# A change to a kernel

A Trainium2 kernel in raw Bass. Each change is traced through the code before it is run; then its result is given, and at the end why.

## The inputs

From the reference program:

~~~python
D_MODEL = 1024
BATCH = 1
SEQ = 512
DEPTH = 1
CHUNK = 64
Q_BLOCK = 128
HEAD_DIM = 64
FOX_HEADS = D_MODEL // 2 // HEAD_DIM
RWKV_HEADS = D_MODEL // 2 // HEAD_DIM
FOX_WIDTH = FOX_HEADS * HEAD_DIM
RWKV_WIDTH = RWKV_HEADS * HEAD_DIM
MIX_WIDTH = FOX_WIDTH + RWKV_WIDTH
DECAY_LORA = 64
AAA_LORA = 64
GATE_LORA = 160
D_FF = ((8 * D_MODEL // 3 + 255) // 256) * 256
NORM_EPS = 1e-6
LNX_EPS = 64e-5
FOX_COLS = 3 * FOX_WIDTH + FOX_HEADS
RWKV_COLS = 3 * RWKV_WIDTH + DECAY_LORA + AAA_LORA + GATE_LORA
W_IN_COLS = FOX_COLS + RWKV_COLS
HG_HEADS = 8
HG_DK = 128
HG_DV = 128
HG_CHUNK = 64
RET_HEADS = 4
RET_DK = 256
RET_DV = 512
RET_CHUNK = 128
ROPE_BASE = 10000.0
PEER_HEADS = 8
PEER_NKEYS = 128
PEER_N_EXPERTS = PEER_NKEYS * PEER_NKEYS
PEER_QDIM = 256
PEER_HALF = PEER_QDIM // 2
PEER_TOPK = 16
PEER_BLOCK = 128
IN_WIDTH = (2 * HG_HEADS * HG_DK + 2 * HG_HEADS * HG_DV + 2 * RET_HEADS * RET_DK
            + 2 * RET_HEADS * RET_DV + 2 * D_MODEL)
def setup_inputs(seed=0):
    out = dict(first_inputs(seed))
    for name, value in second_inputs(seed + 1).items():
        if name != "x":
            out[name + "_2"] = value
    return out
def setup_inputs(seed=0):
    import zlib
    import numpy as np
    out = dict(_drawn_inputs(seed))
    spreads = {}
    factors = {'rwkv_w_up': 8.0,
     'rwkv_ln_w': 2.92,
     'rwkv_ln_b': 2.941,
     'ffn_norm_post': 3.296,
     'norm_mix_w_2': 3.634,
     'hg_norm_w_2': 22.739,
     'norm_ffn_w_2': 29.352,
     'final_norm_w_2': 7.695}
    for name, (base, spread) in spreads.items():
        noise = np.random.default_rng([zlib.crc32(name.encode()), seed]).standard_normal(out[name].shape)
        drawn = base * np.exp(spread * noise) if base else spread * noise
        out[name] = __import__('jax').numpy.asarray(drawn.astype(out[name].dtype))
    for name, factor in factors.items():
        out[name] = (out[name] * factor).astype(out[name].dtype)
    return out
~~~

## The kernel

This version passes the check below. Parts that the changes do not touch are left out, as marked.

~~~python
from contextlib import ExitStack
import numpy as np
import concourse.bass as bass
from concourse import mybir
ALU = mybir.AluOpType
ACT = mybir.ActivationFunctionType
AX = mybir.AxisListType
F32 = mybir.dt.float32
F32R = mybir.dt.float32r
U32 = mybir.dt.uint32
P = 128
T = 512
D = 1024
KD = D // P
TT = T // P
# ... lines 16 to 20 left out
KF = FF // P
HG_H, HG_D = 8, 128
RET_H, RET_DK, RET_DV = 4, 256, 512
PEER_H, PEER_K, NKEY = 8, 16, 128
# ... lines 25 to 28 left out
RING = 4
NBANK = 4
# ... lines 31 to 33 left out
N_FOX = 13
N_RW = 14
B_FOX = 0
B_RW = B_FOX + N_FOX
B_WOUT = B_RW + N_RW
B_FFN = B_WOUT + KD
B_DOWN = B_FFN + 2 * KF
B_HG = B_DOWN + 3 * KD
B_RET = B_HG + 4 * HG_H
B_MERGE = B_RET + 12 * RET_H
B_WOUT2 = B_MERGE + 5 * KD
B_PQ = B_WOUT2 + KD
B_U = B_PQ + 2 * PEER_H
B_V = B_U + NKEY
N_BLOCKS = B_V + NKEY
NU_ROUTE = 12
# ... lines 50 to 52 left out
B_S = B_U + NU_ROUTE * TT
LEAD = 2
# ... lines 55 to 65 left out
CCOL, NCST = {}, 0
# ... lines 67 to 71 left out
        self.eng, self.sem, self.n, self.loop = eng, sem, 0, 0
# ... lines 73 to 81 left out
        self.loop, self.at, self.per, self.count = it * per, self.n, per, count
# ... lines 83 to 86 left out
def build(nc, xt, par_d, cst_d, sel_d, rot_d, rmask_d, small_d, keys_d, wstream, gates_d, hidden_d, out):
    with ExitStack() as ctx:
        def sb(name, shape, dt=F32):
            return ctx.enter_context(nc.sbuf_tensor(name, shape, dt))
        def sem(name):
            return ctx.enter_context(nc.semaphore(name))
        NT = 75
        arena = sb("arena", [P, NT, T])
        base = nc.sbuf_base - NT * T * 4
        def over(name, first, tiles, dt=F32R):
# ... lines 97 to 109 left out
        ring = sb("ring", [P, RING, D])
        ring_lo = nc.alloc_sbuf_tensor_at("ring_lo", [P, RING, D], F32R, offset=nc.sbuf_base - RING * D * 4)
        ring_hi = sb("ring_hi", [P, RING, D], F32R)
        par = sb("par", [P, NPAR])
        cst = sb("cst", [P, NCST])
        bank = [ctx.enter_context(nc.psum_tensor(f"bank{b}", [P, 512], F32)) for b in range(8)]
# ... lines 116 to 119 left out
        def tile(i):
            return arena[:, i, :]
# ... lines 122 to 124 left out
        def pp(name, i=0):
            return par[:, PCOL[name] + i:PCOL[name] + i + 1]
# ... lines 127 to 146 left out
        loaded = [sem(f"loaded{r}") for r in range(RING)]
        block_used = sem("block_used")
        evac = sem("evac")
        in_x = [sem(f"in_x{i}") for i in range(4)]
        in_par, in_cst, in_small = sem("in_par"), sem("in_cst"), sem("in_small")
# ... lines 152 to 156 left out
        fc_z, fc_ln = sem("forget_z"), sem("forget_ln")
        cum_ready, exp_ready, hg_exp = sem("decays_cumulated"), sem("decays_exp"), sem("hg_chunk_decays")
# ... lines 159 to 165 stand in the diff
        xs_ready = sem("xs_ready")
        xg_hi, xg_ready = sem("gain_hi"), sem("gain_split")
        o_hi_ready, o_ready = sem("branch_hi"), sem("branch_split")
        resid_ready = sem("resid_ready")
        shifted = sem("shifted")
# ... lines 171 to 173 left out
        ft_ready, ft_out, fo_ready, fo_out = sem("fox_pT_psum"), sem("fox_pT"), sem("fox_out_psum"), sem("fox_out")
        rw_inv, rw_inv_out = sem("rwkv_inverse_roots"), sem("rwkv_roots_spread")
        rw_pe, rw_act, rw_dve = sem("rwkv_products"), sem("rwkv_act"), sem("rwkv_dve")
# ... lines 177 to 187 left out
        def xr(k):
            return xres[:, k, :]
        XS = [(xs[:, k, :], xs[:, KD + k, :]) for k in range(KD)]
# ... lines 191 to 194 left out
        TA, TB = 0, 8
        Q0, K0, VF0, VT0 = 16, 20, 24, 28
        RR, RK, RV, LAT, GL, GFT, RAW = 32, 36, 40, 44, 45, 46, 47
        DTMP = 49
        TR, TK = RR, RK
        RA, LW, RG, OF = 53, 58, 24, 62
        KKT, BON, RKR, FZ = TB, LW, 57, 53
# ... lines 202 to 204 left out
        WT, U0, UU, SH = 4, 12, 54, 50
        HS = [[40, 41, 42, 43, 44, 45, 46, 47], [48, 49, 70, 71, 72, 73, 74, 50]]
# ... lines 207 to 213 stand in the diff
        MS = [(40, 41), (42, 43), (44, 45), (46, 47), (48, 49), (70, 71), (72, 73), (16, 17)]
        GND, GNS, GNR = 40, 44, 70
# ... lines 216 to 218 left out
        RTT = dict(Q=16, K=18, VF=20, QR=24, KR=26, VT=28, AM=32, T=32, SQ=36, RT=37, R2=38, G=39, COS=43, MASK=45)
# ... lines 220 to 226 left out
        RW_PE, RW_ACT, RW_DVE = 28, 16, 12
# ... lines 228 to 234 stand in the diff
                for r in range(RING):
                    sp.wait_ge(block_used, i * RING + (r + 1 - RING))
                    sp.dma_start(ring[:, r, :], wstream[bass.ds(i * RING + r, 1)].rearrange("a p n -> (a p) n")
                                 ).then_inc(loaded[r], 16)
            for n in range(N_BLOCKS // RING * RING, N_BLOCKS):
                sp.wait_ge(block_used, n + 1 - RING)
                sp.dma_start(ring[:, n % RING, :], wstream[n]).then_inc(loaded[n % RING], 16)
            sp.wait_ge(out_ready, KD)
            sp.dma_start(out.rearrange("(k p) t -> p k t", p=P), arena[:, OUT:OUT + KD, :]).then_inc(stored, 16)
            sp.wait_ge(stored, 16)
        @block.tensor
        def _(pe):
            st = Steps(pe, pe_s)
            def ready(n, it=0, per=0):
                if n < B_S:
                    pe.wait_ge(w_split, it * per + (n + 1))
                else:
                    pe.wait_ge(u_lo, it * per + (n - B_S + 1))
            def three(out_, n, k, x, start, stop):
                wh, wl = ring_hi[:, n % RING, k * P:(k + 1) * P], ring_lo[:, n % RING, k * P:(k + 1) * P]
# ... lines 255 to 260 stand in the diff
                k = 0
                total = sum(c for _, c in blocks)
                for n, c in blocks:
                    ready(n, it, per_n)
# ... lines 265 to 269 left out
                    mm.then_inc(block_used, 1)
            def norm_sum(i, k):
                pe.wait_ge(sq_ready, KD * i + k + 1)
                mm = pe.matmul(bank[SUMS[i]][:, :], cc("ones"), tile(NORM[i][0] + k % 2), start=(k == 0), stop=(k == KD - 1),
                               skip_group_check=True)
                mm.then_inc(sq_used if k < KD - 1 else sum_ready, 1)
# ... lines 276 to 287 stand in the diff
                for k in range(KD):
                    mm = three(bank[n % 2][:, :], n, k, XS[k], k == 0, k == KD - 1)
                mm.then_inc(block_used, 1)
            q = N_FOX + N_RW
            def rw_quarter(i):
                n, part = N_FOX + 2 + i // 4, i % 4
                if part == 0:
                    pe.wait_ge(evac, n - 1)
# ... lines 296 to 298 left out
                if part == 3:
                    mm.then_inc(block_used, 1)
            for s in range(TT):
                pe.wait_ge(evac, N_FOX)
                for m in range(NPAIR):
                    tr = pe.transpose(bank[4 + s][:, m * P:(m + 1) * P], tile(VF0 + m)[:, s * P:(s + 1) * P], cc("ident"))
                tr.then_inc(vt_ready, 1)
            su = arena[:, SMALL:SMALL + 3, :]
            pe.wait_ge(in_small, 32)
            for m in range(NPAIR):
                cols = slice(m * P, (m + 1) * P)
                pe.wait_ge(rw_act, 2 if m == 0 else 1 + 3 * m)
                pe.matmul(bank[0][:, :], su[0:64, 0, cols], tile(LAT)[0:64, :], start=True, stop=True).then_inc(rw_pe, 1)
# ... lines 312 to 318 left out
            def fox_scores(u):
# ... lines 320 to 336 left out
                pe.matmul(b[:, t * P:n], maskr[:, 0, 0:P], maskr[:, 0, P:2 * P], start=False, stop=True,
                          skip_group_check=True).then_inc(fs_ready, 1)
            def fox_out(u):
# ... lines 340 to 343 left out
                    pe.wait_ge(rw_act, 15)
# ... lines 345 to 350 stand in the diff
                for s in range(t + 1):
                    tr = pe.transpose(bt[:, s * P:(s + 1) * P], tile(PR0 + u % 2)[:, s * P:(s + 1) * P], cc("ident"))
                tr.then_inc(ft_ready, 1)
# ... lines 354 to 359 stand in the diff
                for s in range(t + 1):
                    mm = pe.matmul(bo[e * HD:(e + 1) * HD, t * P:(t + 1) * P], tile(VT0 + s)[:, h * HD:(h + 1) * HD],
                                   tile(PT0 + u % 2)[:, s * P:(s + 1) * P], start=(s == 0), stop=(s == t),
                                   skip_group_check=True)
                mm.then_inc(fo_ready, 1)
            def head_sums(b, m, src):
                for t in range(TT):
                    mm = pe.matmul(bank[b][:, t * 8 + 2 * m:t * 8 + 2 * m + 2], src[:, t * P:(t + 1) * P],
                                   cc("bones").rearrange("p (e d) -> p e d", e=2)[:, :, 0], start=True, stop=True,
                                   skip_group_check=True)
# ... lines 370 to 461 left out
            shv = arena[:, SH:SH + 4, :].rearrange("p a b -> p (a b)").rearrange("p (c n) -> p c n", c=NCH)
            def head_scores(h, k):
                m, e = h // 2, h % 2
                rows = slice(e * HD, (e + 1) * HD)
                for g in range(TT):
                    cols = slice(g * P, (g + 1) * P)
# ... lines 468 to 476 stand in the diff
                    pe.wait_ge(rw_dve, base_dve + 4 * c - 1)
                    for h in range(8):
                        m, e = h // 2, h % 2
                        rows = slice(e * HD, (e + 1) * HD)
                        mm = pe.matmul(bank[6 - e][trow, m * HD:(m + 1) * HD], tile(WT + m)[rows, c * C:(c + 1) * C],
                                       shv[rows, c, m * HD:(m + 1) * HD], start=True, stop=True, skip_group_check=True)
                    mm.then_inc(rw_pe, 1)
                head_scores(c, 0)
                if c < NCH - 1:
                    pe.wait_ge(rw_dve, base_dve + 4 * c + 1)
                    for h in range(8):
# ... lines 488 to 490 left out
                        pe.matmul(dst, v4(tile(MK + m))[trow, g, rows], v4(tile(MV + m))[trow, g, rows],
                                  start=True, stop=False, skip_group_check=True)
                        mm = pe.matmul(dst, v4(tile(MB + m))[trow, g, rows], tile(UU + g)[trow, h * HD:(h + 1) * HD],
                                       start=False, stop=True, skip_group_check=True)
# ... lines 495 to 502 stand in the diff
                if e == 0 and m >= 2:
                    pe.wait_ge(rw_act, ba + m - 1)
                for g in range(TT):
                    cols = slice(g * P, (g + 1) * P)
                    pe.matmul(yb[rows, cols], v4(tile(MV + m))[:, g, rows], tile(MS[h][0])[:, cols],
                              start=True, stop=False, skip_group_check=True)
                    mm = pe.matmul(yb[rows, cols], tile(UU + g)[:, h * HD:(h + 1) * HD], tile(MS[h][1])[:, cols],
                                   start=False, stop=False, skip_group_check=True)
                    for c in (2 * g, 2 * g + 1):
                        if c:
                            mm = pe.matmul(yb[rows, c * C:(c + 1) * C], shv[rows, c, m * HD:(m + 1) * HD],
                                           tile(TR + m)[rows, c * C:(c + 1) * C], start=False, stop=(c % 2 == 1),
                                           skip_group_check=True)
# ... lines 516 to 569 left out
                    tr = pe.transpose(bank[4][:, g * P:(g + 1) * P], tile(H_["I"])[:, g * P:(g + 1) * P], cc("ident"))
# ... lines 571 to 573 left out
                    tr = pe.transpose(bank[5][:, g * P:(g + 1) * P], tile(H_["KD"])[:, g * P:(g + 1) * P], cc("ident"))
# ... lines 575 to 577 left out
                    mm = pe.matmul(bank[6][:, cols], tile(H_["KD"])[:, cols], tile(H_["QD"])[:, cols],
                                   start=True, stop=True, skip_group_check=True)
# ... lines 580 to 594 left out
                            mm = pe.matmul(bank[7][:, c * C:(c + 1) * C], H_["S"](c), tile(H_["QD"])[:, c * C:(c + 1) * C],
                                           start=False, stop=(c % 2 == 1), skip_group_check=True)
# ... lines 597 to 601 left out
            with pe.Fori(0, RET_H) as h:
# ... lines 603 to 632 left out
                for j in range(4):
# ... lines 634 to 640 left out
                    for t in range(TT):
                        for s in range(t + 1):
                            mm = pe.matmul(bank[7][:, t * P:(t + 1) * P], tile(R_["VT"] + s)[:, j * P:(j + 1) * P],
                                           tile(R_["AM"] + s)[:, (t - s) * P:(t - s + 1) * P], start=(s == 0), stop=(s == t),
                                           skip_group_check=True)
# ... lines 646 to 691 left out
            with pe.Fori(0, NTG // 2) as i:
                for b in range(2 * NU_GATES):
                    product(q + b, [(n + b, KD)], XS, i, 2 * NU_GATES, 2 * NU_GATES)
                    for u in (2 * b, 2 * b + 1):
                        pe.wait_ge(oh_dve, i * 16 + u + 1)
                        pe.wait_ge(oh_act, i * 16 + u + 1)
                        for j in range(4):
                            dst = bank[5 + u % 2][:, j * P:(j + 1) * P]
                            pe.matmul(dst, oneH[:, u % NHOT, j, :], oneB[:, u % NHOT, j, :], start=True, stop=False,
                                      skip_group_check=True)
                            mm = pe.matmul(dst, oneL[:, u % NHOT, j, :], oneB[:, u % NHOT, j, :], start=False, stop=True,
                                           skip_group_check=True)
# ... lines 704 to 731 left out
            norm_sums(6, KD)
        @block.scalar
        def _(act):
            st = Steps(act, act_s)
# ... lines 736 to 745 stand in the diff
            def norm_square(i, k, src):
                if k >= 2:
                    act.wait_ge(sq_used, (KD - 1) * i + k - 1)
                elif i:
                    act.wait_ge(root_used, i)
                A(tile(NORM[i][0] + k % 2), src(k), ACT.Square).then_inc(sq_ready, 1)
            def norm_root(i):
                act.wait_ge(sum_ready, i + 1)
                A(tile(NORM[i][0]), bank[SUMS[i]][:, :], ACT.Sqrt, scale=1.0 / D, bias=pp("eps")).then_inc(root_ready, 1)
            def norm_squares(i, src, first_wait):
                for k in range(KD):
                    first_wait(k)
                    norm_square(i, k, src)
                norm_root(i)
            def xs_hi(src, wait):
                for k in range(KD):
                    wait(k)
# ... lines 763 to 784 stand in the diff
            for s in range(TT):
                act.wait_ge(vt_ready, s + 1)
                A(tile(VT0 + s), bank[4 + s][:, :], ACT.Copy).then_inc(vt_out, 1)
            act.wait_ge(shifted, 3)
            A(tile(GL), tile(GL), ACT.Sigmoid).then_inc(rw_act, 1)
            for m in range(NPAIR):
                act.wait_ge(rw_pe, 3 * m + 1)
                A(tile(LW + m), bank[0][:, :], ACT.Sigmoid, bias=pp("w0", m)).then_inc(rw_act, 1)
                act.wait_ge(rw_pe, 3 * m + 2)
                A(tile(RA + m), bank[1][:, :], ACT.Sigmoid, bias=pp("a0", m)).then_inc(rw_act, 1)
# ... lines 795 to 805 left out
            def fox_copy(u):
# ... lines 807 to 811 left out
                A(tile(PT0 + u % 2)[:, 0:n], bank[6 + u % 2][:, 0:n], ACT.Copy).then_inc(ft_out, 1)
                if h % 2 == 1 and t == TT - 1:
                    act.wait_ge(fo_ready, u + 1)
# ... lines 815 to 825 stand in the diff
                        A(tile(DT4[m]), tile(RK + m), ACT.Square, scale=pp("k_k", m)).then_inc(rw_act, 1)
# ... lines 827 to 882 left out
            A(roots[:, 0, :], bank[4][:, 0:TT * 8], ACT.Sqrt, scale=1.0 / HD, bias=pp("ln_eps")).then_inc(rw_act, 1)
            for k in range(4):
                act.wait_ge(rw_dve, bd + 4 + k + 1)
                A(XS[4 + k][0], tile(ORW + k), ACT.Copy).then_inc(hi_ready, 1)
            for k in range(KD):
                act.wait_ge(block_used, B_WOUT + 4 * (k // 4) + 2 + k % 4 // 2 + 1)
                A(tile(MO[1] + k), bank[q % NBANK][:, :], ACT.Copy).then_inc(evac, 1)
                q += 1
# ... lines 891 to 907 stand in the diff
                norm_square(3, k, lambda k: tile(MO[3] + k))
            norm_root(3)
            norm_squares(4, xr, lambda k: act.wait_ge(resid_ready, KD + k + 1))
            H_ = HGT
            act.dma_start(arena[:, RTT["COS"]:RTT["COS"] + 2, :], rot_d).then_inc(in_rot, 16)
# ... lines 913 to 922 stand in the diff
                A(dch[:, 4, 0:NCH], ch(tile(H_["CU"]))[:, :, MID], ACT.Exp).then_inc(hg_exp, 1)
                A(tile(H_["EP"]), tile(H_["CC"]), ACT.Exp).then_inc(hg_exp, 1)
                A(tile(H_["EM"]), tile(H_["CC"]), ACT.Exp, scale=-1.0).then_inc(hg_act, 1)
                for j, dst in ((1, "I"), (2, "Q")):
                    act.wait_ge(block_used, h * 4 + B_HG + j + 1)
                    A(tile(H_[dst]), bank[(q + j) % NBANK][:, :], ACT.Copy).then_inc(evac, 1)
                act.wait_ge(hg_pe, h * 6 + 1)
# ... lines 930 to 938 stand in the diff
                A(tile(H_["RT"]), bank[6][:, :], ACT.Sqrt, scale=1.0 / HG_D, bias=pp("eps")).then_inc(hg_act, 1)
# ... lines 940 to 942 left out
            with act.Fori(0, RET_H) as h:
                for j in range(8):
                    act.wait_ge(block_used, h * 12 + B_RET + j + 1)
# ... lines 946 to 951 stand in the diff
                st.enter(h, 4, RET_H)
# ... lines 953 to 958 stand in the diff
                st.leave()
                act.wait_ge(rt_pe, h * 16 + 16)
                A(tile(R_["RT"]), bank[4][:, :], ACT.Sqrt, scale=1.0 / RET_DV, bias=pp("eps")).then_inc(rt_act, 1)
            q += 12 * RET_H
            for k in range(24):
                if k == 9:
                    act.wait_ge(rt_dve, 12 * RET_H + 1)
                A(OHL[k][0], tile(OHG + k), ACT.Copy).then_inc(o_hi_ready, 1)
            def merged_hi(k):
                act.wait_ge(mg_dve, k + 1)
# ... lines 969 to 980 stand in the diff
            merged_hi(KD - 1)
            for k in range(KD):
                act.wait_ge(block_used, B_WOUT2 + k + 1)
                A(tile(WO2 + k), bank[q % NBANK][:, :], ACT.Copy).then_inc(evac, 1)
                q += 1
# ... lines 986 to 994 stand in the diff
                    act.wait_ge(tk_pe, 4 * t + b + 1)
                    A(tile(PST + 4 * t + b), bank[4 + b][:, :], ACT.Copy).then_inc(tk_act, 1)
            def gelu(n, b, j, it=0, per=0):
                act.wait_ge(block_used, it * per + n + 1)
                act.wait_ge(hst[j % 2], it * (8 * per) + (16 * (j // 2) + 16))
                A(tile(UT + j % 2), bank[b % NBANK][:, :], ACT.Gelu_apprx_tanh).then_inc(evac, 1)
                act.wait_ge(evac, it * per + b + 1)
                act.dma_start(hidden_d[bass.ds(it * per + j, 1)].rearrange("a p n -> (a p) n"), tile(UT + j % 2)
                              ).then_inc(hst[j % 2], 16)
            for x in hst + gst:
# ... lines 1005 to 1010 stand in the diff
                        A(bestv[:, :, :], bestv[:, :, :], ACT.Exp).then_inc(tk_exp, 1)
                act.wait_ge(tk_pe, t + 17)
                A(arena[:, PTT:PTT + 3, bass.ds(t * P, P)], bank[4][:, 0:384].rearrange("p (j t) -> p j t", j=3),
                  ACT.Copy).then_inc(tk_act, 1)
            j0 = NU_ROUTE * TT
            q += j0
            def expert_hi(n, it=0, per=0):
                r = n % RING
                act.wait_ge(loaded[r], it * (4 * per) + 16 * (n // RING + 1))
# ... lines 1020 to 1026 stand in the diff
                    by_token = gbuf.rearrange("p (j t) -> p t j", t=TG)
                    act.wait_ge(gst[hb], i * 16 + 16)
                    for b in range(NU_GATES):
                        bb = NU_GATES * hb + b
                        expert_hi(B_S + bb + LEAD, i, 2 * NU_GATES)
                        gelu(B_U + j0 + bb, q + bb, j0 + bb, i, 2 * NU_GATES)
                        for u in (2 * b, 2 * b + 1):
                            act.wait_ge(oh_pe, i * 16 + (8 * hb + u + 1 + NHOT))
                            A(by_token[:, 4 * u:4 * u + 4, :], v4(bank[5 + u % 2][:, :]), ACT.Copy).then_inc(oh_act, 1)
# ... lines 1036 to 1087 left out
            for b in range(JG - LEAD):
                expert_hi(N_BLOCKS - JG + LEAD + b)
            norm_squares(6, xr, lambda k: act.wait_ge(resid_ready, 3 * KD + k + 1))
# ... lines 1091 to 1112 stand in the diff
            TSM, TTN, STT, CP = ve.tensor_scalar, ve.tensor_tensor, ve.scalar_tensor_tensor, ve.tensor_copy
            def xs_lo(u, src, k, done=None):
                ve.wait_ge(hi_ready, KD * u + k + 1)
                TTN(XS[k][1], src(k), XS[k][0].bitcast(F32), ALU.subtract).then_inc(xs_ready, 1)
            def norm_root(i):
                ve.wait_ge(root_ready, i + 1)
                ve.reciprocal(tile(NORM[i][1]), tile(NORM[i][0])).then_inc(root_used, 1)
                ve.wait_ge(root_used, i + 1)
            def norm_add(i, gain, src):
                norm_root(i)
                st.go(STT(src(0), src(0), pp(gain, 0), tile(NORM[i][1]), ALU.mult, ALU.mult))
                for k in range(KD):
# ... lines 1125 to 1127 left out
                    TTN(xr(k), xr(k), src(k), ALU.add).then_inc(resid_ready, 1)
            def norm_scale(i, gain, u, count):
                norm_root(i)
                dst = lambda k: tile(NORM[i][2] + k % 2)
                for k in range(KD + 1):
                    if k < KD:
                        if k >= 2:
                            ve.wait_ge(xs_ready, KD * u + k - 1)
                        STT(dst(k), xr(k), pp(gain, k), tile(NORM[i][1]), ALU.mult, ALU.mult).then_inc(scaled, 1)
# ... lines 1137 to 1166 stand in the diff
            st.go(CP(maskr[:, 0, P:2 * P], cc("neg")))
            st(CP(cumr[32:40, 0, :], tile(GFT)[32:40, :]))
            TTN(cumr[32:40, 1, :], tile(GFT)[32:40, :], cumr[32:40, 0, :].bitcast(F32), ALU.subtract).then_inc(fc_ready, 1)
# ... lines 1170 to 1295 left out
            for m in range(NPAIR):
                ve.wait_ge(rw_pe, bp + m + 1)
                TTN(tile(GND + m), tile(YY + m), bank[4 + m][:, :], ALU.subtract).then_inc(rw_dve, 1)
# ... lines 1299 to 1301 left out
            for m in range(NPAIR):
                st(STT(tile(GND + m), tile(GND + m), pp("ln_w", m), bank[4 + m][:, :], ALU.mult, ALU.mult))
                st(STT(tile(GND + m), tile(GND + m), pp("ln_b", m), tile(BON + m), ALU.add, ALU.add))
                TTN(tile(ORW + m), tile(GND + m), tile(RG + m), ALU.mult).then_inc(rw_dve, 1)
# ... lines 1306 to 1312 stand in the diff
                st.enter(i, 4, KF // 2)
                for j in range(2):
                    ve.wait_ge(evac, i * 4 + q + 2 * j + 2)
# ... lines 1316 to 1320 left out
                    TTN(lo, gu[:, 4 + j, :], hi.bitcast(F32), ALU.subtract).then_inc(ffn_pair, 1)
# ... lines 1322 to 1325 left out
            st(TTN(lbt[:, 1, :], par[:, PCOL["lb0"]:PCOL["lb0"] + 8], lbt[:, 0, :], ALU.subtract))
            TTN(lbt[:, 2, :], par[:, PCOL["lb1"]:PCOL["lb1"] + 8], lbt[:, 0, :], ALU.subtract).then_inc(lb_ready, 1)
            ve.wait_ge(lb_ready, 2)
            st(TTN(lbt[:, 2, :], lbt[:, 1, :], lbt[:, 2, :], ALU.add))
            st(ve.reciprocal(lbt[:, 2, :], lbt[:, 2, :]))
# ... lines 1331 to 1337 stand in the diff
                st.enter(h, 18, HG_H)
                ve.wait_ge(evac, h * 4 + q + 1)
# ... lines 1340 to 1348 left out
                st.go(TTN(tile(H_["KD"]), tile(H_["K"]), tile(H_["EM"]), ALU.mult))
# ... lines 1350 to 1387 left out
                    st.go(STT(tile(R_["T"]), x1, sc, cos, ALU.mult, ALU.mult))
                    st.go(STT(tile(R_["T"] + 1), x2, sc, sin, ALU.mult, ALU.mult))
                    st.go(STT(tile(R_["T"] + 2), x1, sc, sin, ALU.mult, ALU.mult))
                    st(STT(tile(R_["T"] + 3), x2, sc, cos, ALU.mult, ALU.mult))
                    TTN(tile(R_[dst]), tile(R_["T"]), tile(R_["T"] + 1), ALU.subtract).then_inc(rt_dve, 1)
                    TTN(tile(R_[dst] + 1), tile(R_["T"] + 2), tile(R_["T"] + 3), ALU.add).then_inc(rt_dve, 1)
# ... lines 1394 to 1421 left out
            xs_lo(4, lambda k: tile(MRG + k), KD - 1)
            for k in range(KD):
                ve.wait_ge(evac, q + 1)
                q += 1
                TTN(xr(k), xr(k), tile(WO2 + k), ALU.add).then_inc(resid_ready, 1)
# ... lines 1427 to 1433 stand in the diff
                q += 1
# ... lines 1435 to 1444 stand in the diff
                ve.wait_ge(tk_act, 4 * (t + 1))
                sc = arena[:, PST + 4 * t:PST + 4 * t + 4, :].rearrange("p a b -> p (a b)")
# ... lines 1447 to 1649 left out
~~~

## The check

Each version is built for the chip and then run in the instruction-level simulator with its race detector on. The run must end, and the outputs must be finite and agree with the reference within bounds. A version can fail by a data race, a semaphore race, a deadlock, NaN or inf, wrong values, a read of memory that it has not written, or a refusal by the build. The simulator fills memory that was never written with NaN and refuses most reads of bytes that still belong to an earlier tile. The race detector takes semaphore waits and drains, with what follows from them, as order. Queue order serves between TensorE's matmuls and transposes, except in the row-tile case below; on another engine it does not order a compute instruction's write after an earlier compute instruction's read, whatever the distance. It also counts as data races, when nothing orders them, two engines on one PSUM bank and 32-partition quadrant, reads included; two matmuls from different row tiles of one tiling mode into one bank and quadrant; and two Pool instructions in which different Q7 cores both read or both write the same 16 partitions, the cores being counted from each operand's start partition. A wait on an engine's compute instruction covers its earlier compute instructions. Most reads of SBUF or PSUM bytes last written under another tensor's name are refused, padding included.

## Change 1, to the kernel above

~~~diff
--- before.py
+++ after.py
@@ -159,7 +159,8 @@
         lb_ready = sem("lower_bound")
         tk_sub, tk_exp = sem("route_shifted"), sem("route_exp")
         w_split = sem("weights_split")
-        split_hi = sem("split_hi")
+        split_hi, dense_hi = sem("split_hi"), sem("dense_hi")
+        first_hi = sem("first_block_hi")
         u_hi, u_lo = sem("expert_hi"), sem("expert_split")
         scaled = sem("scaled")
         hi_ready = sem("hi_ready")
@@ -207,7 +208,7 @@
         ORW = 66
         SMALL, SELT = 72, 70
         PT0, PR0 = 66, 68
-        NORM = [(60, 62, 63), (66, 68, 69), (66, 68, 16), (16, 18, 19), (16, 18, 19), (16, 18, 19), (32, 34, 35)]
+        NORM = [(60, 65, None), (66, 68, 69), (66, 68, 16), (16, 18, 19), (16, 18, 19), (16, 18, 19), (32, 34, 35)]
         SUMS = [4, 4, 4, 4, 4, 4, 0]
         MO = [None, 24, None, 66]
         YY = 36
@@ -228,7 +229,7 @@
         block = ctx.enter_context(nc.Block())
         @block.sync
         def _(sp):
-            sp.wait_ge(in_x[2], 16)
+            sp.wait_ge(in_x[1], 16)
             for r in range(RING):
                 sp.dma_start(ring[:, r, :], wstream[r]).then_inc(loaded[r], 16)
             with sp.Fori(1, N_BLOCKS // RING) as i:
@@ -255,6 +256,10 @@
                 pe.matmul(out_, wh, x[0], start=start, stop=False, skip_group_check=True)
                 pe.matmul(out_, wh, x[1], start=False, stop=False, skip_group_check=True)
                 return pe.matmul(out_, wl, x[0], start=False, stop=stop, skip_group_check=True)
+            def keep_clock(b, count):
+                r = B_WOUT % RING
+                for _ in range(count):
+                    pe.matmul(bank[b][:, :], ring_hi[:, r, 0:P], ring_hi[:, r, 0:T], start=True, stop=True, skip_group_check=True)
             def product(q, blocks, rhs, it=0, per_q=0, per_n=0, chunk_wait=None):
                 if q >= NBANK:
                     pe.wait_ge(evac, it * per_q + q - NBANK + 1)
@@ -276,12 +281,13 @@
             def norm_sums(i, parts):
                 for k in range(parts):
                     norm_sum(i, k)
-            pe.wait_ge(in_cst, 16)
-            norm_sums(0, KD)
             def xs_chunks(u):
                 return lambda k: pe.wait_ge(xs_ready, KD * u + k + 1)
             for n in range(N_FOX):
                 product(n, [(n, KD)], XS, chunk_wait=xs_chunks(0) if n == 0 else None)
+                if n == 0:
+                    pe.wait_ge(in_cst, 16)
+                    norm_sums(0, KD)
             for n in (N_FOX, N_FOX + 1):
                 pe.wait_ge(evac, n - 1)
                 ready(n)
@@ -345,6 +351,12 @@
                 if u < N_RW - 2:
                     rw_quarter(4 * u)
                     rw_quarter(4 * u + 1)
+                if u == N_RW - 2:
+                    ready(B_WOUT)
+                if u >= N_RW - 2:
+                    if u % 8 == 0:
+                        pe.wait_ge(fo_out, m)
+                    keep_clock(2 + (m + 1) % 2, 4 - t)
                 pe.wait_ge(fnorm, u + 1)
                 if u >= 2:
                     pe.wait_ge(ft_out, u - 1)
@@ -354,6 +366,8 @@
                 if u < N_RW - 2:
                     rw_quarter(4 * u + 2)
                     rw_quarter(4 * u + 3)
+                if u >= N_RW - 2:
+                    keep_clock(2 + (m + 1) % 2, 4 - t)
                 pe.wait_ge(ft_out, u + 1)
                 if e == 0 and t == 0 and m >= 2:
                     pe.wait_ge(fo_out, m - 1)
@@ -468,9 +482,12 @@
                     mm = pe.matmul(bank[2 * e + k][:, cols], tile((TK, TB)[k] + m)[rows, cols], tile(TR + m)[rows, cols],
                                    start=True, stop=True, skip_group_check=True)
                 mm.then_inc(rw_pe, 1)
+            ready(B_WOUT)
+            keep_clock(7, 4)
             pe.wait_ge(rw_act, base_act)
             pe.wait_ge(rw_dve, base_dve)
             for c in range(NCH):
+                keep_clock(4, 1)
                 g, p = c // 2, c % 2
                 trow = slice(p * HD, (p + 1) * HD)
                 if c > 0:
@@ -495,8 +512,10 @@
                     mm.then_inc(rw_pe, 1)
                 head_scores(c, 1)
             bp, bd, ba = base_pe + 30, base_dve + 31, base_act
+            keep_clock(6, 2)
             pe.wait_ge(rw_dve, bd)
             for h in range(8):
+                keep_clock(6, 1)
                 m, e = h // 2, h % 2
                 rows = slice(e * HD, (e + 1) * HD)
                 yb = bank[4 + m % 2]
@@ -736,10 +755,10 @@
             def A(out_, in_, f, **kw):
                 return act.activation(out_, in_, f, **kw)
             act.dma_start(par[:, :], par_d).then_inc(in_par, 16)
-            act.dma_start(cst[:, :], cst_d).then_inc(in_cst, 16)
             for i in range(4):
                 act.dma_start(xres[:, 2 * i:2 * i + 2, :], xt.rearrange("(k p) t -> p k t", p=P)[:, 2 * i:2 * i + 2, :]
                               ).then_inc(in_x[i], 16)
+            act.dma_start(cst[:, :], cst_d).then_inc(in_cst, 16)
             act.dma_start(arena[:, SMALL:SMALL + 3, :], small_d).then_inc(in_small, 16)
             act.dma_start(arena[32:40, SELT:SELT + 2, :].rearrange("p a b -> p (a b)"), sel_d).then_inc(in_small, 16)
             act.wait_ge(in_par, 16)
@@ -763,22 +782,23 @@
                     A(XS[k][0], src(k), ACT.Copy).then_inc(hi_ready, 1)
             def norm_hi(i, count):
                 xs_hi(lambda k: tile(NORM[i][2] + k % 2), lambda k: act.wait_ge(scaled, count + k + 1))
-            norm_squares(0, xr, lambda k: act.wait_ge(in_x[k // 2], 16))
-            norm_hi(0, 0)
-            for n in range(N_FOX):
-                act.wait_ge(block_used, n + 1)
-                A(tile((Q0 + n, K0 + n - 4, RAW, VF0 + n - 9)[0 if n < 4 else 1 if n < 8 else 2 if n == 8 else 3]),
-                  bank[n % NBANK][:, :], ACT.Copy).then_inc(evac, 1)
-                if n == 10:
-                    act.wait_ge(shifted, 1)
-                    act.wait_ge(fc_z, 1)
-                    z = arena[32:40, FZ + 1, :]
-                    st(A(z, z, ACT.Exp, scale=-1.0))
-                    A(z, z, ACT.Ln, bias=1.0).then_inc(fc_ln, 1)
+            def dense(n, it=0, per=0):
+                r = n % RING
+                act.wait_ge(loaded[r], it * (4 * per) + 16 * (n // RING + 1))
+                A(ring_hi[:, r, :], ring[:, r, :], ACT.Copy).then_inc(dense_hi, 1)
+            for k in range(KD):
+                act.wait_ge(in_x[k // 2], 16)
+                A(XS[k][0], xr(k), ACT.Copy, scale=pp("attn_pre", k)).then_inc(hi_ready, 1)
+            act.wait_ge(loaded[0], 16)
+            A(ring_hi[:, 0, :], ring[:, 0, :], ACT.Copy).then_inc(first_hi, 1)
+            for k in range(KD):
+                norm_square(0, k, xr)
+            norm_root(0)
+            act.wait_ge(fc_z, 1)
+            z = arena[32:40, FZ + 1, :]
+            st(A(z, z, ACT.Exp, scale=-1.0))
+            A(z, z, ACT.Ln, bias=1.0).then_inc(fc_ln, 1)
             q = N_FOX + N_RW
-            for n in (N_FOX, N_FOX + 1):
-                act.wait_ge(block_used, n + 1)
-                A(tile(RAW + n % 2), bank[n % 2][:, :], ACT.Copy).then_inc(evac, 1)
             act.wait_ge(shifted, 2)
             A(tile(GFT)[0:32, :], tile(GFT)[0:32, :], ACT.Sigmoid).then_inc(rw_act, 1)
             A(tile(LAT)[0:64, :], tile(LAT)[0:64, :], ACT.Tanh).then_inc(rw_act, 1)
@@ -815,11 +835,6 @@
                     m = h // 2
                     A(tile(OF + m), bank[2 + m % 2][:, :], ACT.Copy).then_inc(fo_out, 1)
             def rw_prepare(u):
-                if u < N_RW - 2:
-                    n = N_FOX + 2 + u
-                    act.wait_ge(block_used, n + 1)
-                    act.wait_ge(shifted, n - 13)
-                    A(tile(RAW + n % 2), bank[n % 2][:, :], ACT.Copy).then_inc(evac, 1)
                 if u == 12:
                     act.wait_ge(shifted, 11)
                     for m in range(NPAIR):
@@ -891,17 +906,22 @@
                 act.wait_ge(evac, q)
                 norm_square(1, k, lambda k: tile(MO[1] + k))
             norm_root(1)
+            for b in range(3):
+                dense(B_FFN + b)
             norm_squares(2, xr, lambda k: act.wait_ge(resid_ready, k + 1))
-            norm_hi(2, KD)
+            norm_hi(2, 0)
             with act.Fori(0, KF // 2) as i:
                 for j in range(4):
                     act.wait_ge(block_used, i * 4 + B_FFN + j + 1)
                     act.wait_ge(ffn_pair, i * 2 + j // 2 + 1)
                     A(gu[:, j, :], bank[(q + j) % NBANK][:, :], ACT.Silu if j % 2 == 0 else ACT.Copy).then_inc(evac, 1)
+                    dense(B_FFN + j + 3, i, 4)
             q += 2 * KF
             act.wait_ge(ffn_pair, KF + 2)
             for k in range(KD):
-                act.wait_ge(block_used, B_DOWN + 3 * (k + 1))
+                for b in range(3 * k, 3 * k + 3):
+                    act.wait_ge(block_used, B_DOWN + b + 1)
+                    dense(B_DOWN + b + 3)
                 A(tile(MO[3] + k), bank[q % NBANK][:, :], ACT.Copy).then_inc(evac, 1)
                 q += 1
                 act.wait_ge(evac, q)
@@ -913,10 +933,11 @@
             act.dma_start(arena[:, RTT["MASK"]:RTT["MASK"] + 4, :], rmask_d).then_inc(in_rot, 16)
             act.wait_ge(lb_ready, 1)
             A(lbt[:, 1:3, :], lbt[:, 1:3, :], ACT.Exp).then_inc(lb_ready, 1)
-            norm_hi(4, 2 * KD)
+            norm_hi(4, KD)
             with act.Fori(0, HG_H) as h:
                 act.wait_ge(block_used, h * 4 + B_HG + 1)
                 A(tile(H_["F"]), bank[q % NBANK][:, :], ACT.Sigmoid).then_inc(evac, 1)
+                dense(B_HG + 3, h, 4)
                 act.wait_ge(hg_dve, h * 6 + 2)
                 A(tile(H_["LF"]), tile(H_["F"]), ACT.Ln).then_inc(hg_act, 1)
                 act.wait_ge(hg_dve, h * 6 + 3)
@@ -930,9 +951,12 @@
                 A(tile(H_["IT"]), bank[4][:, :], ACT.Copy).then_inc(hg_act, 1)
                 act.wait_ge(hg_pe, h * 6 + 2)
                 A(tile(H_["KT"]), bank[5][:, :], ACT.Copy).then_inc(hg_act, 1)
+                dense(B_HG + 4, h, 4)
+                dense(B_HG + 5, h, 4)
                 act.wait_ge(block_used, h * 4 + B_HG + 4)
                 act.wait_ge(hg_dve, h * 6 + 1)
                 A(tile(H_["G"]), bank[(q + 3) % NBANK][:, :], ACT.Silu).then_inc(evac, 1)
+                dense(B_HG + 6, h, 4)
                 act.wait_ge(hg_pe, h * 6 + 5)
                 A(tile(H_["SQ"]), bank[7][:, :], ACT.Square).then_inc(hg_act, 1)
                 act.wait_ge(hg_pe, h * 6 + 6)
@@ -946,6 +970,7 @@
                     if j == 0:
                         act.wait_ge(rt_dve, h * 12 + 1)
                     A(tile(R_["Q"] + j), bank[(q + j) % NBANK][:, :], ACT.Copy).then_inc(evac, 1)
+                    dense(B_RET + j + 3, h, 12)
                 for s in range(TT):
                     act.wait_ge(rt_pe, h * 16 + (3, 4, 7, 8)[s])
                     A(tile(R_["VT"] + s), bank[4 + 3 * (s % 2)][:, :], ACT.Copy).then_inc(rt_act, 1)
@@ -953,6 +978,7 @@
                 for j in range(4):
                     act.wait_ge(block_used, h * 12 + B_RET + 8 + j + 1)
                     A(tile(R_["G"] + j), bank[(q + 8 + j) % NBANK][:, :], ACT.Silu).then_inc(evac, 1)
+                    dense(B_RET + 8 + j + 3, h, 12)
                     act.wait_ge(rt_pe, h * 16 + 8 + 2 * j + 1)
                     st.go(A(arena[:, bass.ds(h * 4 + (ORET + j), 1), :].rearrange("p a t -> p (a t)"), bank[7][:, :], ACT.Copy))
                     A(tile(R_["SQ"]), bank[7][:, :], ACT.Square).then_inc(rt_act, 1)
@@ -969,12 +995,16 @@
                 A(XS[k][0], tile(MRG + k), ACT.Copy).then_inc(hi_ready, 1)
             for k in range(KD):
                 for j in range(4):
+                    if j == 3:
+                        act.wait_ge(block_used, B_MERGE + 5 * k + 4)
+                        dense(B_MERGE + 5 * k + 6)
                     act.wait_ge(block_used, B_MERGE + 5 * k + (5 if j == 3 else j + 1))
                     if k and j == 0:
                         act.wait_ge(mg_dve, k)
                     A(tile(MGT + j if j < 3 else MRG + k), bank[q % NBANK][:, :], ACT.Sigmoid if j < 2 else ACT.Copy
                       ).then_inc(evac, 1)
                     q += 1
+                    dense(B_MERGE + 5 * k + (7 if j == 3 else j + 3))
                     if k == KD - 1 and j == 1:
                         for m in range(KD - 1):
                             merged_hi(m)
@@ -986,9 +1016,15 @@
                 act.wait_ge(resid_ready, 2 * KD + k + 1)
                 A(XG[k][0], xr(k), ACT.Copy, scale=pp("ffn_norm", k)).then_inc(xg_hi, 1)
                 norm_square(5, k, xr)
+                dense(B_WOUT2 + k + 3)
             norm_root(5)
             act.dma_start(arena[:, PSUB:PSUB + 4, :].rearrange("p a b -> p (a b)"), keys_d).then_inc(in_keys, 16)
-            norm_hi(5, 3 * KD)
+            for k in range(2 * PEER_H - 1):
+                act.wait_ge(block_used, B_PQ + k + 1)
+                dense(B_PQ + k + 3)
+                if k < KD:
+                    act.wait_ge(scaled, 2 * KD + k + 1)
+                    A(XS[k][0], tile(NORM[5][2] + k % 2), ACT.Copy).then_inc(hi_ready, 1)
             q += 2 * PEER_H
             for t in range(TT):
                 for b in range(4):
@@ -1005,6 +1041,7 @@
                 act.sem_inc(x, 16)
             with act.Fori(0, TT) as t:
                 for j in range(NU_ROUTE):
+                    dense(B_U + j + 2, t, NU_ROUTE)
                     gelu(B_U + j, q + j, j, t, NU_ROUTE)
                     if j == NU_ROUTE - 4:
                         act.wait_ge(tk_sub, t + 1)
@@ -1020,7 +1057,7 @@
                 A(ring_hi[:, r, :], ring[:, r, :], ACT.Copy).then_inc(u_hi, 1)
             act.wait_ge(tk_act, 20)
             act.sem_inc(oh_act, 2)
-            act.wait_ge(u_hi, LEAD)
+            act.sem_inc(u_hi, LEAD)
             with act.Fori(0, NTG // 2) as i:
                 for hb in range(2):
                     gbuf = arena[:, GBUF + 8 * hb:GBUF + 8 * hb + 8, :].rearrange("p a b -> p (a b)")
@@ -1091,22 +1128,35 @@
         @block.gpsimd
         def _(pool):
             one = cst[:, CCOL["ones"][0]:CCOL["ones"][0] + 1].to_broadcast([P, D])
-            def split(r, n, it, hi_done, lo_done):
+            def split(r, n, it, hi_done, lo_done, first=0):
                 pool.wait_ge(loaded[r], it * 16 + 16)
                 pool.tensor_tensor(ring_hi[:, r, :], ring[:, r, :], one, ALU.mult).then_inc(hi_done, 1)
                 pool.wait_ge(hi_done, n + 1)
+                if first:
+                    pool.wait_ge(lo_done, first)
                 pool.tensor_tensor(ring_lo[:, r, :], ring[:, r, :], ring_hi[:, r, :].bitcast(F32), ALU.subtract
                                    ).then_inc(lo_done, 1)
             pool.wait_ge(in_cst, 16)
-            for r in range(RING):
-                split(r, r, 0, split_hi, w_split)
-            with pool.Fori(1, B_S // RING) as i:
+            def remainder(r, n, lo_done):
+                pool.wait_ge(dense_hi, n - B_FFN + 1)
+                pool.tensor_tensor(ring_lo[:, r, :], ring[:, r, :], ring_hi[:, r, :].bitcast(F32), ALU.subtract
+                                   ).then_inc(lo_done, 1)
+            pool.sem_inc(split_hi, 1)
+            for r in range(1, RING):
+                split(r, r, 0, split_hi, w_split, r)
+            with pool.Fori(1, B_FFN // RING) as i:
                 for r in range(RING):
                     split(r, i * RING + r, i, split_hi, w_split)
-            for n in range(B_S // RING * RING, B_S):
+            for n in range(B_FFN // RING * RING, B_FFN):
                 split(n % RING, n, n // RING, split_hi, w_split)
-            for n in range(B_S, B_S + LEAD):
-                split(n % RING, n - B_S, n // RING, u_hi, u_lo)
+            first = -(-B_FFN // RING)
+            for n in range(B_FFN, first * RING):
+                remainder(n % RING, n, w_split)
+            with pool.Fori(first, B_S // RING) as i:
+                for r in range(RING):
+                    remainder(r, i * RING + r, w_split)
+            for n in range(B_S // RING * RING, B_S + LEAD):
+                remainder(n % RING, n, w_split if n < B_S else u_lo)
         @block.vector
         def _(ve):
             st = Steps(ve, dve_s)
@@ -1137,30 +1187,43 @@
                     if k:
                         ve.wait_ge(scaled, count + k)
                         xs_lo(u, dst, k - 1)
-            for x in in_x:
-                ve.wait_ge(x, 16)
             ve.wait_ge(in_par, 16)
+            for k in range(KD):
+                ve.wait_ge(hi_ready, k + 1)
+                STT(XS[k][1], xr(k), pp("attn_pre", k), XS[k][0].bitcast(F32), ALU.mult, ALU.subtract).then_inc(xs_ready, 1)
+            ve.wait_ge(first_hi, 1)
+            TTN(ring_lo[:, 0, :], ring[:, 0, :], ring_hi[:, 0, :].bitcast(F32), ALU.subtract).then_inc(w_split, 1)
             ve.wait_ge(in_cst, 16)
-            norm_scale(0, "attn_pre", 0, 0)
+            norm_root(0)
+            def normed(n, out_, b):
+                ve.wait_ge(block_used, n + 1)
+                TTN(out_, b[:, :], tile(NORM[0][1]), ALU.mult).then_inc(evac, 1)
             dests = [GFT, LAT, GL] + [RR + i for i in range(4)] + [RK + i for i in range(4)] + [RV + i for i in range(4)]
             def shift(n, i):
-                ve.wait_ge(evac, n + 1)
                 raw, d = tile(RAW + n % 2), tile(DTMP)
                 mu = pp("mu", i)
+                normed(n, raw, bank[n % NBANK if n < N_FOX else n % 2])
+                ve.wait_ge(evac, n + 1)
                 st.go(TTN(d[:, 1:T], raw[:, 0:T - 1], raw[:, 1:T], ALU.subtract))
                 st(TSM(d[:, 0:1], raw[:, 0:1], -1.0, None, ALU.mult))
                 STT(tile(dests[i]), d, mu, raw, ALU.mult, ALU.add).then_inc(shifted, 1)
                 ve.wait_ge(shifted, i + 1)
+            for n in range(8):
+                normed(n, tile(Q0 + n), bank[n % NBANK])
             shift(8, 0)
             z, a = arena[32:40, FZ, :], arena[32:40, FZ + 1, :]
             st(TSM(z, tile(GFT)[32:40, :], par[32:40, PCOL["f_bias"]:PCOL["f_bias"] + 1], None, ALU.add))
             st(TSM(a, z, -1.0, None, ALU.mult))
             TTN(a, a, z, ALU.max).then_inc(fc_z, 1)
+            for n in range(9, 11):
+                normed(n, tile(VF0 + n - 9), bank[n % NBANK])
             ve.wait_ge(fc_ln, 1)
             st(TSM(z, z, 0.0, None, ALU.min))
             st(TTN(z, z, a, ALU.subtract))
             st(ve.tensor_tensor_scan(tile(GFT)[32:40, :], cst[32:40, CCOL["ones"][0]:CCOL["ones"][0] + 1].to_broadcast([8, T]), z,
                                      0.0, ALU.mult, ALU.add))
+            for n in range(11, N_FOX):
+                normed(n, tile(VF0 + n - 9), bank[n % NBANK])
             ve.wait_ge(in_small, 32)
             st.go(CP(selr[32:40, :, :], arena[32:40, SELT:SELT + 2, :]))
             st.go(CP(maskr[:, 0, 0:P], cc("ident")))
@@ -1306,7 +1369,7 @@
             for k in range(4, KD):
                 xs_lo(1, lambda k: tile(ORW + k - 4), k)
             norm_add(1, "attn_post", lambda k: tile(MO[1] + k))
-            norm_scale(2, "ffn_pre", 2, KD)
+            norm_scale(2, "ffn_pre", 2, 0)
             ve.sem_inc(ffn_pair, 2)
             q = N_FOX + N_RW + KD
             with ve.Fori(0, KF // 2) as i:
@@ -1331,7 +1394,7 @@
             st(TTN(lbt[:, 0, :], lbt[:, 1, :], lbt[:, 2, :], ALU.mult))
             TSM(lbt[:, 1, :], lbt[:, 0, :], -1.0, 1.0, ALU.mult, ALU.add).then_inc(hg_dve, 1)
             ve.wait_ge(hg_dve, 1)
-            norm_scale(4, "mix_norm", 3, 2 * KD)
+            norm_scale(4, "mix_norm", 3, KD)
             q += KD
             H_ = HGT
             with ve.Fori(0, HG_H) as h:
@@ -1427,7 +1490,7 @@
                 ve.wait_ge(xg_hi, k + 1)
                 STT(XG[k][1], xr(k), pp("ffn_norm", k), XG[k][0].bitcast(F32), ALU.mult, ALU.subtract).then_inc(xg_ready, 1)
             norm_root(5)
-            normed = lambda k: tile(NORM[5][2] + k % 2)
+            query_in = lambda k: tile(NORM[5][2] + k % 2)
             for k in range(2 * PEER_H):
                 ve.wait_ge(block_used, B_PQ + k + 1)
                 TTN(tile(PQ + k), bank[q % NBANK][:, :], tile(NORM[5][1]), ALU.mult).then_inc(evac, 1)
@@ -1435,10 +1498,10 @@
                 if k < KD:
                     if k >= 2:
                         ve.wait_ge(xs_ready, 5 * KD + k - 1)
-                    STT(normed(k), xr(k), pp("ffn_norm", k), tile(NORM[5][1]), ALU.mult, ALU.mult).then_inc(scaled, 1)
+                    STT(query_in(k), xr(k), pp("ffn_norm", k), tile(NORM[5][1]), ALU.mult, ALU.mult).then_inc(scaled, 1)
                 if 1 <= k <= KD:
-                    ve.wait_ge(scaled, 3 * KD + k)
-                    xs_lo(5, normed, k - 1)
+                    ve.wait_ge(scaled, 2 * KD + k)
+                    xs_lo(5, query_in, k - 1)
             io16 = cst[:, CCOL["iota"][0]:CCOL["iota"][0] + 16]
             big = lambda i: arena[:, PBIG + 4 * i:PBIG + 4 * i + 4, :].rearrange("p a b -> p (a b)")
             for t in range(TT):
~~~

### Trace

1. Hunks in order.
- Semaphores: `dense_hi` and `first_hi` are added.
- `NORM[0]` becomes `(60, 65, None)`.
- SP starts its stream after `in_x[1]`.
- PE gains `keep_clock(b, count)`: full 128x512 matmuls into `bank[b]` from `ring_hi` slot `B_WOUT % RING`.
- Norm 0 sums move behind product 0.
- `keep_clock` is placed in `fox_out` (banks 2/3), before the chunk loop (bank 7), inside it (bank 4), after it (bank 6) and in the output head loop (bank 6).
- ACT: the `cst` load comes later, `dense(n)` writes `ring_hi`, and evacuations of blocks 0 to 26 leave ACT.
- Pool: `split` up to `B_FFN`, then `remainder`.
- DVE: computes the `XS` residues from the unscaled x, splits block 0 low, and evacuates through `normed`.
- `scaled` offsets drop by KD; `normed` is renamed `query_in` in the routing part.

2. Constants. FF is on an omitted line; `D_FF` = 2816 gives KF = 22. Then B_WOUT = 27, B_FFN = 35, B_DOWN = 79, B_HG = 103, B_RET = 135, B_MERGE = 183, B_WOUT2 = 223, B_PQ = 231, B_U = 247, B_S = 295.

3. Does `dense_hi` count blocks in order for `remainder`'s `n - B_FFN + 1`? ACT makes 35 to 37, then `B_FFN + j + 3` over 11 trips gives 38 to 81. `B_DOWN + b + 3` gives 82 to 105. HG gives 106, 107, 108, 109 on its first trip and ends at 137. RET gives 138 to 185. The first merge round gives 186, 187, 188, 189, 190, and the last ends at 225. WOUT2 gives 226 to 233, PQ 234 to 248 and routing 249 to 296. Pool's last block is B_S + LEAD - 1 = 296. There is no gap or repeat.

4. Can `dense` overwrite a slot in use, or stall? Loading n needs `block_used >= n - 3`, so block n-4 has finished in PE, and its low half was made before that. HG block 106 needs count 103 while ACT has waited for 104. Block 109 needs 106, and the I/Q copies have waited for 106. RET at j = 0 calls for 138, needing 135 with 136 held. Routing trip strides are `4 * per` = 48 = 16 * 12/4. The counts agree.

5. Block 0: ACT writes high and increments `first_hi`; DVE writes low and increments `w_split`. Could Pool's block 1 low increment satisfy PE's wait for block 0? `pool.wait_ge(lo_done, first)` with first = 1 comes before the block 1 increment, so it cannot. `split_hi` gets one increment from Pool itself, so block 1 reaches 2 = n + 1.

6. Expert handover: `act.sem_inc(u_hi, LEAD)` replaces Pool's two increments, and the next `expert_hi` is 297 = B_S + LEAD, raising it to 3. The DVE consumer is on omitted lines. No fault is visible here.

7. Early norm: tile 65 is `OF + 3`, but that output is written after unit 31, while the last `normed` use is block 26. `XS[k][1]` reads `XS[k][0]` after `hi_ready >= k + 1`. The reciprocal precedes `normed` by `root_used`. `norm_sums` needs `cst`, and `in_cst` is waited for ahead of it. Scaling after the product is algebraically the same, since the factor is per token column. `scaled` now starts with norm 2 at 0, norm 4 at 8 and norm 5 at 16, matching both sides.

8. `keep_clock` source: slot 27 % 4 = 3. `ready(27)` waits for `w_split >= 28`, and block 31 cannot be loaded before `block_used >= 28`. Block 26 is consumed at unit 11. The operand is written and stable.

9. `keep_clock` in `fox_out`. At u = 12, m = 1, the target is bank 2, which held pair 0. There is no `fo_out` wait because 12 % 8 = 4. Did ACT finish reading bank 2? The PE at u = 11 waited for `ft_out >= 12`, an ACT instruction after `fox_copy(7)`'s `OF` copy. A wait on an engine's compute instruction covers its earlier compute instructions, so this is ordered. At u = 16, m = 2, bank 3, `fo_out >= 2` is waited for; at u = 24 bank 2 waits for 3. These close.

10. `keep_clock(7, 4)` stands before the `base_act` and `base_dve` waits. Any earlier users of bank 7 after fox are on omitted lines, so this stays undecided. Bank 4 in the chunk loop is likewise not decided by printed lines.

11. Bank 6 after the chunk loop. In the loop the PE writes `bank[6 - e][trow, m * HD:(m + 1) * HD]`, the state's contribution to the U rows, so even heads use bank 6. Which PE wait shows that its reader has finished?
- c = 0: no such product; wait `base_dve + 1` comes before `tile(UU + g)` is read.
- c = 1: wait base + 3, bank 5/6 product, then wait base + 5 before `UU` is used in the state matmul. That wait covers the step that turned the product into `UU`.
- c = 6: wait base + 23, product, wait base + 25.
- c = 7: wait `base_dve + 27`, product into banks 5 and 6, `head_scores(7, 0)`. The block `if c < NCH - 1` is skipped, and its wait with it. Then `head_scores(7, 1)`.

12. Could `head_scores` contain a wait that closes this? Its printed body is slices, a matmul into `bank[2 * e + k]` and `mm.then_inc(rw_pe, 1)`. It has no wait. Between the c = 7 product and `keep_clock(6, 2)` only the assignment of `bp, bd, ba` remains. The next wait, `pe.wait_ge(rw_dve, bd)` with bd = base + 31, follows the added call.

13. Is a reader certain? The c = 7 product must reach SBUF tile `UU + 3`, which the output loop reads as a matmul operand after `bd`. The Trainium skill's PSUM page says TensorE cannot read PSUM and GpSimd cannot touch it, so the reader is DVE or ACT. It can begin only after the product, which itself starts after base + 27. By the pattern of c = 1 to 6, it is reported at base + 29. Nothing makes the PE's added matmuls follow that read.

14. Extent: `keep_clock` writes all 512 columns on 128 partitions with `start=True`. It overlaps partitions 64 to 127 and columns 0 to 255 of the unread product. The PE reaches it straight from its queue, so dummy data can replace U before it is read. The same overlap is also a bank and quadrant conflict. The calls inside the h loop come after the `bd` wait and are harmless in that respect.

15. Ranking: the bank 6 write is certain to be unordered on every schedule. Wrong values could follow, but the detector meets the unordered access pair itself. The streaming counts and early normalisation close. The forecast is a data race between `keep_clock(6, 2)` and the evacuation of the last chunk's U product.

Verdict before the run: it fails with a data race (chance of passing: 6 in 100).

### Result

The version failed with a data race.

~~~text
PsumBankConflict: PSUM bank conflict (core 0): DVE READ(bank0) and the earlier PE WRITE(bank0) both use PSUM bank 0, partitions 0-31, and nothing orders them: the earlier instruction is PE instruction #385 and engine DVE is only synchronized with PE instructions through #368.
Prior Instruction I-565 :  PE Matmult wait:S[rwkv_act]>=2 out=[dt.float32@bank0_set:[[512, 128], [1, 512]]] in=[dt.float32@arena_set+22528:[[38400, 64], [1, 512]], dt.float32@arena_set+36864:[[38400, 64], [1, 128]]] start_tensor_calc=True stop_tensor_calc=True tile_size=(64, 128) tile_position=(0, 0)  update:S[rwkv_products]++1
Current Instruction I-10591 : DVE TensorTensor wait:S[block_used]>=15 out=[dt.float32@arena_set+24064:[[38400, 128], [1, 512]]] in=[dt.float32@bank0_set:[[512, 128], [1, 512]], dt.float32@arena_set+33280:[[38400, 128], [1, 512]]] op=AluOpType.mult  update:S[evac]++1
~~~

## Trying a fix

Block 14 is the fault. The DVE reads bank 0 after `block_used` >= 15 and multiplies it by tile 65 (33280 / 512) into tile 47: `normed` inside `shift(14, 2)`. PE #385 multiplies tile 44 (`LAT`) into bank 0 after `rw_act` >= 2. Those two increments need only `shifted` >= 2, so only block 13's read. Formerly ACT copied both blocks before them; the change moved these copies to the DVE. Before #385 the PE must wait for evacuation 15, `N_FOX + 2`. A wait on `evac` names that read directly, and raising `rw_act` to 3 would do it through ACT.

The same slip, a PE write with no wait for the bank's reader, stands at `keep_clock(6, 2)` (steps 11 to 14). Bank 4, already its target in the chunk loop, avoids the unread product.

~~~diff
--- before.py
+++ after.py
@@ -312,4 +312,5 @@
             su = arena[:, SMALL:SMALL + 3, :]
             pe.wait_ge(in_small, 32)
+            pe.wait_ge(evac, N_FOX + 2)
             for m in range(NPAIR):
                 cols = slice(m * P, (m + 1) * P)
@@ -513,5 +514,5 @@
                 head_scores(c, 1)
             bp, bd, ba = base_pe + 30, base_dve + 31, base_act
-            keep_clock(6, 2)
+            keep_clock(4, 2)
             pe.wait_ge(rw_dve, bd)
             for h in range(8):
~~~

Evacuation 15 follows the DVE's read of block 14, and evacuation 16 needs a block that the PE computes later, so the count is unambiguous. The new wait needs nothing from the LoRA products, so a deadlock is unlikely. Bank 4 is rewritten by the output heads with `start=True`. The risks are later: `keep_clock(7, 4)` precedes the base waits, and the readers of banks 4, 6 and 7 stand on omitted lines. Chance of passing: 60 in 100.

The patched version passed the check.

The run confirms the added `evac` wait for the reported pair; the patched version was not run on a chip. The wait cures that fault, and the PE gives up starting the first LoRA product before block 14's evacuation. No run tested the bank 6 hunk alone: its reader, and whether bank 4 is free, rest on left-out lines. It keeps both added matmuls. `rw_act` 3 for m = 0 is another place to mend.

## Why change 1 failed

The deciding rule is in the check: two engines on one PSUM bank and 32-partition quadrant need an order, reads included. Before the change, ACT's own copies of blocks 13 and 14 stood ahead of its first two `rw_act` increments, and a wait on an engine's compute instruction covers its earlier compute instructions.

A chip could give wrong values too. The PSUM page of the Trainium skill reports an error and wrong reads when PE writes and VectorE reads one bank and quadrant together, and if the product lands first, block 14 is simply overwritten. Not run on a chip.

The trace in hindsight. The forecast of a data race was right, but by a wrong cause. Steps 11 to 15 decided it with bank 6, and the reported pair is on bank 0, long before the chunk loop. Step 15 is false where it says "The streaming counts and early normalisation close": the early normalisation leaves block 14's read open. Step 7 checked tile 65 and `root_used`, never bank reuse after the evacuations changed engine. The bank 6 fault stays likely: the patched version has bank 4 in place of `keep_clock(6, 2)`, but no message names it, and its reader is on left-out lines. The doubts of step 10 on banks 7 and 4 drew no report in the patched version. Step 6 also rested on left-out lines.

To carry over. When PSUM evacuations move from one engine to another, check every later write into those banks: a wait on the old engine's semaphore may have covered the evacuation only because that engine did it earlier in its own stream.
